# A change to a kernel

A Trainium2 kernel in raw Bass. Each change is traced through the code before it is run; then its result is given, and at the end why.

## The inputs

From the reference program:

~~~python
D_MODEL = 2048
BATCH = 1
SEQ = 256
DEPTH = 1
MEM_LEN = 256
RWKV_HEADS = 16
RWKV_HEAD_DIM = 64
RWKV_WIDTH = RWKV_HEADS * RWKV_HEAD_DIM
ATT_Q_HEADS = 16
ATT_KV_HEADS = 4
ATT_HEAD_DIM = 64
ATT_WIDTH = ATT_Q_HEADS * ATT_HEAD_DIM
ATT_KV_WIDTH = ATT_KV_HEADS * ATT_HEAD_DIM
MIX_WIDTH = RWKV_WIDTH + ATT_WIDTH
WINDOW = 128
BLOCK = 128
DECAY_RANK = 96
ICLR_RANK = 96
VRES_RANK = 64
GATE_RANK = 256
GN_EPS = 64e-5
RWKV_COLS = 3 * RWKV_WIDTH + 2 * DECAY_RANK + 2 * ICLR_RANK + GATE_RANK
IN_COLS = RWKV_COLS + ATT_WIDTH + 2 * ATT_KV_WIDTH
N_BUCKETS = 32
MAX_DISTANCE = 128
XATT_HEADS = 4
XATT_HEAD_DIM = 128
XATT_WIDTH = XATT_HEADS * XATT_HEAD_DIM
N_GROUPS = 4
EXPERTS_PER_GROUP = 8
TOP_K = 2
D_EXPERT = 512
EPS = 1e-6
NEG_INF = -1e30
kernel_name = "hymba_rwkv7_swa_hmoe_encoder"
~~~

The reference program's inputs, by name, type and shape:

~~~text
x: float32 [1, 256, 2048]
mem: float32 [1, 256, 2048]
w_in: float32 [1, 2048, 5248]
shift_prev: float32 [1, 3712]
shift_next: float32 [1, 3712]
decay_w0: float32 [1, 2, 1024]
decay_w2: float32 [1, 2, 96, 1024]
iclr_a0: float32 [1, 2, 1024]
iclr_a2: float32 [1, 2, 96, 1024]
gate_w2: float32 [1, 256, 1024]
vres_v0: float32 [0, 1024]
vres_w1: float32 [0, 1024, 64]
vres_w2: float32 [0, 64, 1024]
k_k: float32 [1, 1024]
k_a: float32 [1, 1024]
r_k: float32 [1, 1024]
ln_x_gain: float32 [1, 1024]
ln_x_bias: float32 [1, 1024]
att_sink: float32 [1, 16]
att_out_gain: float32 [1, 1024]
rel_bias_table: float32 [32, 16]
w_out: float32 [1, 2048, 2048]
norm_mix: float32 [1, 2048]
norm_xatt: float32 [1, 2048]
mem_norm: float32 [1, 2048]
xatt_wq: float32 [1, 2048, 512]
xatt_wk: float32 [1, 2048, 512]
xatt_wv: float32 [1, 2048, 512]
xatt_wo: float32 [1, 512, 2048]
norm_moe: float32 [1, 2048]
router_coarse_w: float32 [1, 2048, 4]
router_coarse_b: float32 [1, 4]
router_fine_w: float32 [1, 2048, 32]
router_fine_b: float32 [1, 4, 8]
expert_w_gate: float32 [1, 4, 8, 2048, 512]
expert_w_up: float32 [1, 4, 8, 2048, 512]
expert_w_down: float32 [1, 4, 8, 512, 2048]
final_norm: float32 [2048]
~~~

## The kernel

This version passes the check below. Parts that the changes do not touch are left out, as marked.

~~~python
import math
from contextlib import ExitStack
import numpy as np
import concourse.bass as bass
from concourse import mybir
F32 = mybir.dt.float32
I32 = mybir.dt.int32
ALU = mybir.AluOpType
ACT = mybir.ActivationFunctionType
AX = mybir.AxisListType
ds = bass.ds
P = 128
D, T, TB = 2048, 256, 2
# ... lines 14 to 17 left out
CH = 64
NCH = T // CH
AH = 16
BAND = 3 * P
XH, XD = 4, 128
NE, NG, EPG, F = 32, 4, 8, 512
# ... lines 24 to 29 left out
ID, BO, MK, SM, SU, ON, IO, TV, LT, HB, TH, IC = 0, 128, 256, 512, 768, 896, 1024, 1088, 1092, 1156, 1157, 1161
# ... lines 31 to 62 left out
class Chain:
    def __init__(self, eng, sem):
        self.eng, self.sem, self.base, self.n = eng, sem, 0, 0
    def add(self, ins):
        ins.then_inc(self.sem, 1)
        self.n += 1
    def sync(self):
        self.eng.wait_ge(self.sem, self.base + self.n)
    def link(self, ins):
        self.add(ins)
        self.sync()
    def enter(self, i, per):
        self.before = self.base + self.n
# ... lines 76 to 83 left out
def encoder(nc, a, out):
    with ExitStack() as ctx:
# ... lines 86 to 89 left out
        ring = sb("ring", [P, 3, SLOT])
# ... lines 91 to 95 left out
        aa = rest[:, 24 * T:40 * T].rearrange("p (z c t) -> p z c t", z=2, t=T)
# ... lines 97 to 105 left out
        ps = ctx.enter_context(nc.psum_tensor("ps", [P, 8, 512], F32))
        ident = cst[:, ID:ID + P]
# ... lines 108 to 143 left out
        GG = early[:, 0:2048].rearrange("p (g e i m t) -> p g e i m t", g=4, e=2, i=2, m=2)
        GB, GK = GG[:, :, :, 0], GG[:, :, :, 1]
        XB = early[:, 2048:3072].rearrange("p (g e n) -> p g e n", g=4, e=2)
        X = early[:, 3072:4096].rearrange("p (g m e n) -> p g m e n", g=4, m=2, e=2)
        PRN = [early[:, o:o + 1536].rearrange("p (g e k n) -> p g e k n", g=4, e=2, k=3) for o in (4096, 5632)]
        TT = early[:, 7168:7424].rearrange("p (g n) -> p g n", g=4)
        AR = late[:, 0:1024].rearrange("p (z m t) -> p z m t", z=2, m=2)
        BT = late[:, 1024:1536].rearrange("p (z t) -> p z t", z=2)
        KT = late[:, 1536:2048].rearrange("p (z t) -> p z t", z=2)
        BKh = late[:, 2048:3072].rearrange("p (m z t) -> p m z t", m=2, z=2)
        NB = late[:, 3072:4608].rearrange("p (g n) -> p g n", g=4)
# ... lines 155 to 223 left out
        ya_tr ya_ev rw_sq rw_n2 rw_bonus_in rw_bon rw_q rw_exp rw_prep rw_n2e rw_y0e rw_gram rw_mask rw_gnow rw_v0 rw_sums rw_pv rw_kv rw_x0
        rw_x0ev rw_pt rw_pte rw_rh rw_tte rw_r1 rw_xf rw_xe rw_y0 rw_s rw_se rw_ys rw_yp
# ... lines 226 to 228 left out
        S = {n: sem(n) for n in names}
# ... lines 230 to 408 left out
        def _(pool):
# ... lines 410 to 435 left out
            for n in range(4 * CT):
                pool.wait_ge(S["rw_mask"], n + 1)
                pool.tensor_tensor(PRN[1][:, n % 4, :, 1, :], GB[:, n % 4, :, 0, :], eye, ALU.add).then_inc(S["rw_r1"], 1)
            pool.wait_ge(S["rw_tte"], 4 * CT)
# ... lines 440 to 453 left out
            pool.memset(xg, 0.0).then_inc(S["zeroed"], 1)
            pool.wait_ge(S["zeroed"], 5)
            pool.wait_ge(S["h_out"], 16 * TB)
            def gather():
                pool.indirect_dma_start(xg, None, h_dram.ap(), bass.IndirectOffsetOnAxis(sidx[:, 0:1], 0),
                                        bounds_check=T - 1, oob_is_err=False).then_inc(S["gathered"], 16)
            pool.wait_ge(S["r_cnt"], 1)
            pool.wait_ge(S["m_tr"], 1)
            gather()
            pool.wait_ge(S["r_cntv"], 1)
            blocks = pool.value_load(nblk[0:1, 0:1], min_val=1, max_val=T // CAP)
            with pool.Fori(0, blocks) as b:
                def following(duo, first=False):
                    pool.wait_ge(S["gathered"], 16 * duo + 16)
                    pool.sem_inc(S["pool_step"], 1)
                    pool.wait_ge(S["r_cnt"], duo + 2)
                    pool.wait_ge(S["m_tr"], 4 * duo + 5)
                    pool.sem_inc(S["pool_step"], 1)
                    if first:
                        pool.wait_ge(S["w_part"], 7 * b + 7)
                        pool.sem_inc(S["pool_step"], 1)
                        pool.memset(xg, 0.0).then_inc(S["zeroed"], 1)
                        pool.wait_ge(S["zeroed"], b + 6)
                        pool.sem_inc(S["pool_step"], 1)
                    gather()
                following(b * (NE // 2), first=True)
                with pool.Fori(1, NE // 2) as d:
                    following(b * (NE // 2) + d)
            pool.wait_ge(S["gathered"], blocks * (8 * NE) + 16)
        def stat(n, k):
            return st[:, n * 6 + 2 * k:n * 6 + 2 * k + 2]
# ... lines 485 to 490 stand in the diff
            ac = Chain(act, S["act_chain"])
            A = nc.scalar.activation
            act.dma_start(cst[:], a["cst"]).then_inc(S["cst_in"], 16)
            rows(act, 0)
            def log_and_exp():
                nc.scalar.add_instruction(mybir.InstLoadActFuncSet(name=nc.get_next_instruction_name(), act_func_set_id=LOG_EXP_SET))
            log_and_exp()
            eps = dprm[:, 38:39]
            def squares(n, ready, value):
                src, junk = NORMS[n][0], NORMS[n][1]
                act.wait_ge(ready, value)
                for b in range(TB):
                    A(junk[:, b, :], src[:, b, :], ACT.Square, accum_out=stat(n, 0)[:, b:b + 1]).then_inc(S["sq_done"], 1)
            def std(n, turn_, ready, value, width=D):
                act.wait_ge(S[ready], value)
                A(stat(n, 2), stat(n, 0), ACT.Ln, scale=1.0 / width, bias=eps).then_inc(S["ln_done"], 1)
                act.wait_ge(S["ln_done"], 2 + turn_)
                A(stat(n, 2), stat(n, 2), ACT.Exp, scale=-0.5).then_inc(S["std_done"], 1)
            def turned(n):
                dst, g = NORMS[n][3], NORMS[n][4]
                for k in range(2, KD, 4):
                    act.wait_ge(S["hn_tr"], KD // 2 * n + k // 2 + 1)
                    for c in (k, k + 1):
                        src = ps[:, k // 2, T * (c % 2):T * (c % 2) + T]
                        ins = A(dst[:, c, :], src, ACT.Copy, scale=prm[:, g + c:g + c + 1])
                    ins.then_inc(S["hn_ev_a"], 1)
            for b in range(TB):
                act.wait_ge(S[f"x_in{b}"], 16)
                A(tokB[:, b, :], tokA[:, b, :], ACT.Square, accum_out=stat(0, 0)[:, b:b + 1]).then_inc(S["sq_done"], 1)
                act.wait_ge(S["sq_done"], b + 1)
# ... lines 521 to 525 left out
            def tile_raw(m, n, rows_):
# ... lines 527 to 529 left out
                A(raw[0:rows_, n % 2, 1:T + 1], ps[0:rows_, m % 2, 0:T], ACT.Copy).then_inc(S["tile_ev"], 1)
            def lora_out(c):
                act.wait_ge(S["lora_mm"], c + 1)
                for z in range(2):
                    A(sw[:, z, c, :], ps[:, 2 + z, 0:T], ACT.Sigmoid, bias=prm[:, P_W0 + 8 * z + c:P_W0 + 8 * z + c + 1])
                    A(aa[:, z, c, :], ps[:, 4 + z, 0:T], ACT.Sigmoid, bias=prm[:, P_A0 + 8 * z + c:P_A0 + 8 * z + c + 1])
                A(gg[:, c, :], ps[:, 6, 0:T], ACT.Copy).then_inc(S["lora_ev"], 1)
# ... lines 537 to 543 left out
            for m in range(6, 18):
                act.wait_ge(S["tile_mm"], m)
                src = ps[:, (m - 1) % 2, 0:T]
                if m < 8:
                    A(kx[0:64, m - 6, 0, :], src[0:64], ACT.Copy)
                    A(kx[64:128, m - 6, 1, :], src[64:128], ACT.Copy).then_inc(S["tile_ev"], 1)
                elif m < 10:
                    A(vtok[:, m - 8, :], src, ACT.Copy).then_inc(S["tile_ev"], 1)
                else:
                    A(qT[:, m - 10, :], src, ACT.Copy).then_inc(S["tile_ev"], 1)
# ... lines 554 to 557 left out
            def pt_out(i):
# ... lines 559 to 561 left out
                A(probT[:, i % 2].rearrange("p e b q -> p (e b q)"), ps[:, 6 + i % 2, :], ACT.Copy).then_inc(S["pt_ev"], 1)
# ... lines 563 to 570 left out
            gam = exps[:, 0:8]
            def exponential(p, n, now=False):
                if n == 0:
                    act.wait_ge(S["rw_q"], p + 1)
                if n == 3 and not now:
                    act.wait_ge(S["rw_gnow"], p)
                if n == 0 and not now:
                    act.wait_ge(S["rw_prep"], p)
                if n in (3, 7):
                    q = slice(0, 3) if n == 3 else slice(5, 8)
                    A(gam[:, q], exps[:, 16:19] if n == 3 else exps[:, 28:31], ACT.Exp, scale=-C0).then_inc(S["rw_exp"], 1)
# ... lines 582 to 591 left out
                A(VAR, VAR, ACT.Ln).then_inc(S["rw_std"], 1)
                act.wait_ge(S["rw_std"], 2 * p + 1)
                A(VAR, VAR, ACT.Exp, scale=-0.5).then_inc(S["rw_std"], 1)
            for j in range(24):
                tile_raw(17 + j, 5 + j, P)
                if 1 <= j <= 16:
                    pt_out(j - 1)
                if j < 16:
                    exp_scores(j)
                if j == 17:
                    act.wait_ge(S["sc_sum"], 17)
                    A(skt, skt, ACT.Exp).then_inc(S["ya_sq"], 1)
                if j == 18:
                    act.wait_ge(S["ya_done"], 18)
                    for b in range(TB):
                        A(yajunk[:, b, :], ya[:, b, :], ACT.Square, accum_out=stat(4, 0)[:, b:b + 1]).then_inc(S["ya_sq"], 1)
                if j == 20:
                    for n in range(8):
                        exponential(0, n, now=True)
                    std(4, 1, "ya_sq", 3, C)
                if j == 21:
                    key_norm(0)
            for c in range(CT):
                act.wait_ge(S["ya_tr"], c // 2 * 2 + 2)
                A(yaT[:, c, :], ps[:, 2 + c // 2, T * (c % 2):T * (c % 2) + T], ACT.Copy,
                  scale=prm[:, P_AG + c:P_AG + c + 1]).then_inc(S["ya_ev"], 1)
            def pair_(p, first, last, next_):
                if first:
                    act.wait_ge(S["zeroed"], 4)
                    for n in range(8):
                        exponential(1, n)
                if not last:
                    key_norm(p + 1)
# ... lines 625 to 631 stand in the diff
                        continue
# ... lines 633 to 639 stand in the diff
                    act.wait_ge(S["rw_xf"], 4 * p + g + 1)
                    A(X[:, g].rearrange("p m e n -> p e m n"), ps[:, 2 * g:2 * g + 2, 0:P].rearrange("p e (m n) -> p e m n", m=2),
                      ACT.Copy).then_inc(S["rw_xe"], 1)
                for i in range(3):
                    for z in range(2):
                        act.wait_ge(S["rw_s"], 6 * p + 2 * i + z + 1)
                        A(SS[:, z, i % 2, :], ps[:, S_BANK[i % 2] + 2 * z, T:T + CH], ACT.Copy).then_inc(S["rw_se"], 1)
                if next_:
                    for n in range(8):
                        exponential(p + 2, n)
            pair_(0, True, False, True)
            with act.Fori(0, CT - 3) as i:
                pair_(i + 1, False, False, True)
            pair_(CT - 2, False, False, False)
            pair_(CT - 1, False, True, False)
            head_std(CT - 1)
            squares(1, S["mem_in"], 16)
            std(1, 2, "sq_done", 4)
            turned(1)
            squares(2, S["op_add"], 8)
            std(2, 3, "sq_done", 6)
            for f in range(4):
                act.wait_ge(S["xk_mm"], f + 1)
                A(kxT[:, f, :], ps[:, f, 0:T], ACT.Copy).then_inc(S["xk_ev"], 1)
            for b in range(TB):
                act.wait_ge(S["xk_mm"], 5 + b)
                A(vx[:, b, :], ps[:, 4 + b, :], ACT.Copy).then_inc(S["xk_ev"], 1)
            turned(2)
            def queries(f):
                act.wait_ge(S["xk_mm"], 7 + f)
                A(qxT[:, f, :], ps[:, f % 2, 0:T], ACT.Copy).then_inc(S["xk_ev"], 1)
            def exp_head(h):
                act.wait_ge(S["xs_max"], h + 1)
# ... lines 673 to 676 left out
            def head_turned(h):
                act.wait_ge(S["xs_tr"], h + 1)
                A(xpT[:, h].rearrange("p b t -> p (b t)"), ps[:, 4 + h % 2, :], ACT.Copy).then_inc(S["xs_trev"], 1)
            def head_out(h):
                act.wait_ge(S["xo_mm"], h + 1)
                A(oT[:, h, :], ps[:, 6 + h % 2, 0:T], ACT.Copy).then_inc(S["xo_ev"], 1)
# ... lines 683 to 699 left out
            def rows_turned(n, c0=0):
# ... lines 701 to 703 left out
                A(hnT[:, k:k + 4 - c0, P * b:P * b + P], src, ACT.Copy).then_inc(S["r_ev"], 1)
# ... lines 705 to 717 left out
            ac.link(A(rt[:, 100:108].rearrange("p (b n) -> p b n", b=2), rt[:, 100:108].rearrange("p (b n) -> p b n", b=2), ACT.Exp))
# ... lines 719 to 721 left out
            with act.Fori(0, blocks) as b:
# ... lines 723 to 725 left out
                def table(d):
                    duo = b * (NE // 2) + d
                    act.wait_ge(S["r_tab"], duo + 1)
                    for e in range(2):
                        for h in range(2):
                            ins = A(tab[CAP * h:CAP * h + CAP, ds(2 * d + e, 1)].rearrange("p o v -> p (o v)"),
                                    ps[CAP * e:CAP * e + CAP, 6, 3 * e:3 * e + 3], ACT.Copy)
                    ins.then_inc(S["r_tabok"], 1)
                def turned_rows(j, duo):
                    act.wait_ge(S["r_oht"], duo + 1)
                    act.wait_ge(S["comb"], 4 * j + 4)
                    for e in range(2):
                        for h in range(2):
                            ins = A(OHT[CAP * h:CAP * h + CAP, e], ps[CAP * e:CAP * e + CAP, 7, 0:T], ACT.Copy)
                    ins.then_inc(S["r_ohtok"], 1)
                def job(d, i, first=False, last=False):
# ... lines 742 to 747 left out
                    if i and not last:
# ... lines 749 to 755 left out
                    A(ysb[:, 0:F], ps[:, 4, :], ACT.Copy).then_inc(S["m_ya"], 1)
                    if last:
# ... lines 758 to 763 left out
                        A(ysb[:, F:2 * F], ps[:, 5, :], ACT.Copy).then_inc(S["m_yv"], 1)
# ... lines 765 to 772 left out
                job(NE // 2 - 1, 1, last=True)
# ... lines 774 to 786 left out
            def scaled(t, h):
                A(fin_part(t, h, 0), gained[:, t, F * h:F * h + F], ACT.Copy, scale=stat(5, 2)[:, t:t + 1]).then_inc(S["fin_a"], 1)
# ... lines 789 to 796 left out
        def _(dve):
# ... lines 798 to 831 left out
            dc.link(V.tensor_tensor(dprm[:, 0:30], prm[:, P_SP:P_SP + 30], prm[:, P_SN:P_SN + 30], ALU.add))
            dc.link(V.tensor_scalar(dprm[:, 0:30], dprm[:, 0:30], -1.0, 1.0, ALU.mult, ALU.add))
            dc.link(V.tensor_scalar(dprm[:, 30:38], prm[:, P_KA:P_KA + 8], -1.0, 1.0, ALU.mult, ALU.add))
            def shift(m, n, dst, col, rows_, scratch):
                dve.wait_ge(S["tile_ev"], m + 1)
                r, o = raw[0:rows_, n % 2], scratch[0:rows_, n % 2]
                dc.link(V.tensor_scalar(o, r[:, 1:T + 1], dprm[0:rows_, col:col + 1], None, ALU.mult))
                dc.link(V.scalar_tensor_tensor(o, r[:, 0:T], prm[0:rows_, P_SP + col:P_SP + col + 1], o, ALU.mult, ALU.add))
# ... lines 840 to 851 left out
            def biased(i):
# ... lines 853 to 861 left out
                last = BAND - 1 - (P if qb == 0 else 0)
                keys = slice(last, last - T if last >= T else None, -1)
# ... lines 864 to 866 left out
                dc.link(V.tensor_reduce(negm[:, qb, hs], pr, AX.X, ALU.max))
                dc.link(V.tensor_tensor(negm[:, qb, hs], negm[:, qb, hs], sinkb[:, hs], ALU.max))
# ... lines 869 to 883 left out
            dc.link(V.tensor_tensor(den, den, skt, ALU.add))
            dc.link(V.reciprocal(den, den))
# ... lines 886 to 889 left out
            gam, gam_now = exps[:, 0:8], exps[:, 8:16]
# ... lines 891 to 893 left out
            def tile_of(arr, p):
                return arr[:, ds(p, 1), :].rearrange("p o t -> p (o t)")
# ... lines 896 to 898 left out
            def keys(p):
                dc.link(V.tensor_scalar(ew[:, KKR], tile_of(rkv, p + 8), of(P_KK, p), None, ALU.mult))
                V.tensor_tensor(ew[:, SQ], ew[:, KKR], ew[:, KKR], ALU.mult).then_inc(S["rw_sq"], 1)
            def sums(p, z):
                dc.add(V.tensor_tensor_scan(ew[:, CS0 + z], cst[:, SM:SM + T], tile_of(sw[:, z], p), 0.0, ALU.mult, ALU.add))
# ... lines 904 to 911 left out
                    q = ew[:, (Q0, CS1)[z]].rearrange("p (c t) -> p c t", c=NCH)
                    dc.add(V.tensor_tensor(q, ew[:, CS0 + z].rearrange("p (c t) -> p c t", c=NCH), thb, ALU.subtract))
                dc.add(V.tensor_tensor(exps[:, 16:19], th[:, 0:3], th[:, 1:4], ALU.add))
                dc.add(V.tensor_tensor(exps[:, 28:31], th[:, 4:7], th[:, 5:8], ALU.add))
            def before(p):
                dc.sync()
                dc.add(V.tensor_tensor(ew[:, QA], ew[:, Q0], tile_of(sw[:, 0], p), ALU.subtract))
                V.tensor_tensor(ew[:, Q1], tile_of(sw[:, 1], p), ew[:, CS1], ALU.subtract).then_inc(S["rw_q"], 1)
            def scaled_keys(p, part):
                dc.sync()
                for z in range(2):
                    if part == 0:
                        dc.add(V.tensor_scalar(ew[:, KD0 + z], tile_of(aa[:, z], p), of(P_KA, p), dprm[:, ds(p + 30, 1)], ALU.mult, ALU.add))
                    else:
                        dc.add(V.tensor_tensor(ew[:, KD0 + z], ew[:, KD0 + z], tile_of(rkv, p + 8), ALU.mult))
            def bonus_terms(p):
                dc.sync()
                dc.link(V.tensor_tensor(ew[:, BON], ew[:, KD0], ew[:, KD1], ALU.add))
                V.scalar_tensor_tensor(ew[:, BON], ew[:, BON], of(P_RK, p), tile_of(rkv, p), ALU.mult, ALU.mult).then_inc(S["rw_bonus_in"], 1)
            def square_sums(src):
                V.tensor_scalar(ew[:, SQ], src, 1e-24, None, ALU.max).then_inc(S["rw_n2e"], 1)
            def bonus(p, src):
                dc.add(V.tensor_tensor(ew[:, BON], src, tile_of(rkv, p + 16), ALU.mult))
            def key_norms(p):
                dve.wait_ge(S["rw_nrm"], 2 * p + 2)
            def unit_keys():
                dc.sync()
                dc.add(V.tensor_tensor(ew[:, KKR], ew[:, KKR], ew[:, SQ], ALU.mult))
            def products_ar(p, z):
                dve.wait_ge(S["rw_exp"], 2 * p + z + 1)
                dc.sync()
# ... lines 943 to 962 stand in the diff
                V.tensor_tensor(DSQ, DEV, DEV, ALU.mult).then_inc(S["rw_dsq"], 1)
            def variance(src):
                V.tensor_scalar(VAR, src, 1.0 / 64, GN_EPS, ALU.mult, ALU.add).then_inc(S["rw_vare"], 1)
            def inverse_std(p):
                dve.wait_ge(S["rw_std"], 2 * p + 2)
            def normed_head(p):
                dc.sync()
                dc.link(V.tensor_tensor(DEV, DEV, VAR, ALU.mult))
                dc.add(V.tensor_scalar(DEV, DEV, of(P_LG, p), of(P_LB, p), ALU.mult, ALU.add))
            def gated(p):
                dc.sync()
                dc.link(V.tensor_tensor(DEV, DEV, BNS, ALU.add))
                V.tensor_tensor(tile_of(gg, p), DEV, tile_of(gg, p), ALU.mult).then_inc(S["rw_out"], 1)
            def quotients(p):
                dve.wait_ge(S["rw_exp"], 2 * p)
                for z in range(2):
                    sums(p, z)
                middles()
                about()
                before(p)
            def mask(p, g):
                z = g // 2
                mk = cst[:, MK + P * z:MK + P * z + P].unsqueeze(1).unsqueeze(1).broadcast_to([P, 2, 2, P])
                dve.wait_ge(S["rw_gram"], 4 * p + g + 1)
                V.tensor_tensor(GG[:, g].rearrange("p e i m t -> p e i (m t)"),
                                ps[:, 2 * g:2 * g + 2, 0:T].rearrange("p e (i n) -> p e i n", i=2), mk, ALU.mult).then_inc(S["rw_mask"], 1)
            def pair_(p, first, last, next_):
                for g in range(3):
                    mask(p, g)
                dve.wait_ge(S["rw_sums"], p + 1)
                if not first:
                    deviation(p - 1, ps[:, 6, T:2 * T])
                if not last:
                    square_sums(ps[:, 7, T:2 * T])
                mask(p, 3)
                dc.add(V.tensor_copy(RH.rearrange("p (z b) t -> p z (b t)", z=2), AR[:, :, 1, :]))
                if not last:
                    for part in range(2):
                        scaled_keys(p + 1, part)
                if next_:
                    quotients(p + 2)
                dve.wait_ge(S["rw_pt"], 24 * p + 8)
                if not first:
                    variance(ps[:, 7, T:2 * T])
                V.tensor_copy(PRN[0][:, 3].rearrange("p e k n -> p e (k n)"), ps[:, 6:8, 0:3 * CH]).then_inc(S["rw_pv"], 1)
                if not last:
                    key_norms(p + 1)
# ... lines 1010 to 1016 stand in the diff
                    gated(p - 1)
                dc.add(V.tensor_copy(BNS, ew[:, BON]))
                if not last:
# ... lines 1020 to 1026 stand in the diff
                    dve.wait_ge(S["rw_rh"], 4 * p + g + 1)
                    if g == 3 and not last:
                        bonus(p + 1, ps[:, 5, T:2 * T])
                    rh = RH[:, g, :].rearrange("p (c t) -> p c t", c=2)
                    dc.add(V.tensor_tensor(rh, rh, ps[:, 2 * g:2 * g + 2, P:P + CH], ALU.add))
# ... lines 1032 to 1044 stand in the diff
                dc.link(V.tensor_tensor(Yp[:, CH:T], Yp[:, CH:T], ps[:, 5, T + CH:2 * T], ALU.add))
                V.tensor_tensor(Yp[:, 0:T - CH], Yp[:, 0:T - CH], ps[:, 7, T:2 * T - CH], ALU.add).then_inc(S["rw_yp"], 1)
            projected(19)
            keys(0)
            for z in range(2):
                sums(0, z)
            middles()
            about()
            before(0)
            projected(20)
            dve.wait_ge(S["std_done"], 1)
            for b in range(TB):
                V.tensor_scalar(ya[:, b, :], ya[:, b, :], stat(4, 2)[:, b:b + 1], None, ALU.mult).then_inc(S["ya_hn"], 1)
            projected(21)
            dve.wait_ge(S["rw_n2"], 1)
            square_sums(ps[:, 7, 0:T])
            for part in range(2):
                scaled_keys(0, part)
            bonus_terms(0)
            projected(22)
            key_norms(0)
# ... lines 1066 to 1077 stand in the diff
            dve.sem_inc(S["rw_prep"], 1)
            projected(23)
            for n in range(4):
                dve.wait_ge(S["v_tr"], n + 1)
                V.tensor_copy(Vtok[:, n % 2, F * (n // 2):F * (n // 2) + F], ps[:, 6 + n % 2, :]).then_inc(S["v_ev"], 1)
            keys(1)
            quotients(1)
            pair_(0, True, False, True)
            PER = 41
            with dve.Fori(0, CT - 3) as i:
                dc.enter(i, PER)
                pair_(i + 1, False, False, True)
                dc.leave(PER, CT - 3)
            pair_(CT - 2, False, False, False)
            pair_(CT - 1, False, True, False)
            dve.wait_ge(S["rw_mu"], 1)
            deviation(CT - 1, ps[:, 7, 0:T])
            dve.wait_ge(S["rw_var"], 1)
            variance(ps[:, 7, T:2 * T])
            inverse_std(CT - 1)
            normed_head(CT - 1)
            gated(CT - 1)
            normed(1)
            dve.wait_ge(S["x2_in"], 16)
            for n in range(8):
                b, q = n % 2, slice(F * (n // 2), F * (n // 2) + F)
                dve.wait_ge(S["op_mm"], n + 1)
                V.tensor_tensor(tokA[:, b, q], tokA[:, b, q], ps[:, n, :], ALU.add).then_inc(S["op_add"], 1)
            turned(1)
            normed(2)
            turned(2)
            for h in range(XH):
                dve.wait_ge(S["xs_mm"], h + 1)
                m_ = exps[:, 8 + 2 * h:10 + 2 * h]
                dc.link(V.tensor_reduce(m_, ps[:, 2 + h % 2, :].rearrange("p (b m) -> p b m", b=2), AX.X, ALU.max))
# ... lines 1113 to 1115 left out
                dc.link(V.reciprocal(dn, dn))
# ... lines 1117 to 1147 left out
            def ranks(x, n, pairs, out_):
# ... lines 1149 to 1156 left out
                dc.link(V.tensor_reduce(out_, pairs, AX.X, ALU.add))
# ... lines 1158 to 1162 left out
            dc.link(V.tensor_scalar(goh, rank[:, :, 0:NG], 0.0, None, ALU.is_equal))
# ... lines 1164 to 1167 left out
            dc.link(V.tensor_reduce(fs, t32.rearrange("p b (g x) -> p b x g", g=NG), AX.X, ALU.add))
# ... lines 1169 to 1171 left out
            dc.link(V.tensor_scalar(both, rank, 2.0, None, ALU.is_lt))
# ... lines 1173 to 1191 left out
            dc.link(V.tensor_reduce(f2, two, AX.X, ALU.add))
# ... lines 1193 to 1198 left out
            dc.link(V.tensor_tensor(pos, ps[:, 1, 0:2 * NE].rearrange("p (b n) -> p b n", b=2), free, ALU.add))
# ... lines 1200 to 1206 left out
            dc.link(V.tensor_reduce(cnt[:, 4:5], ps[:, 3, 0:NE], AX.X, ALU.max))
            dc.link(V.tensor_tensor(cnt[:, 0:4], cnt[:, 4:5].broadcast_to([P, 4]), cst[:, TH:TH + 4], ALU.is_gt))
            dc.link(V.tensor_reduce(cnt[:, 5:6], cnt[:, 0:4], AX.X, ALU.add))
# ... lines 1210 to 1220 left out
            dc.link(V.tensor_tensor(w1, w1, pg, ALU.mult))
            dc.link(V.reciprocal(w1, w1))
            dc.link(V.tensor_tensor(w1, w1, stat(3, 2).unsqueeze(2), ALU.mult))
            dc.link(V.tensor_tensor(w2, w1, ex, ALU.mult))
# ... lines 1225 to 1250 left out
            with dve.Fori(0, blocks) as b:
# ... lines 1252 to 1257 left out
                def job(d, i, first=False, last=False):
                    duo = b * (NE // 2) + d
                    j = b * NE + 2 * d + i
                    if i and not last:
                        picked(duo + 1)
                    if last:
# ... lines 1264 to 1271 left out
                    if not first and not last:
# ... lines 1273 to 1278 left out
                    if not first and not last:
                        add_rows(j - 1, 2, COMB_BANK)
                        add_rows(j - 1, 3, COMB_BANK)
                    if last:
                        dc.link(V.tensor_scalar(pos, pos, -float(CAP), None, ALU.add))
# ... lines 1284 to 1292 left out
                    if last:
# ... lines 1294 to 1300 left out
                    if i and not last:
# ... lines 1302 to 1309 left out
                job(NE // 2 - 1, 1, last=True)
# ... lines 1311 to 1327 left out
        def _(pe):
            mm = nc.tensor.matmul
            tr = nc.tensor.transpose
# ... lines 1331 to 1336 left out
            def turn(n):
                src = NORMS[n][2]
                for k in range(KD):
                    for b in range(TB):
                        o = T * (k % 2) + P * b
                        ins = tr(ps[:, k // 2, o:o + P], src[:, b, P * k:P * k + P], ident)
# ... lines 1343 to 1346 left out
            def first_turn(b, k):
                o = T * (k % 2) + P * b
                return tr(ps[:, k // 2, o:o + P], tokB[:, b, P * k:P * k + P], ident)
# ... lines 1350 to 1355 left out
            for i in range(2):
                tr(ps[:, 7, P * i:P * i + P], praw[:, i, :], ident)
            for j in range(3):
                ins = tr(ps[:, 7, 208 + 2 * j:210 + 2 * j], plow[:, j:j + 4 * DR - 2:3], ident[0:2, 0:2])
# ... lines 1360 to 1439 left out
            def turn_p(i):
# ... lines 1441 to 1443 left out
                for e in range(2):
                    for b in range(TB):
                        o = P * (2 * e + b)
                        ins = tr(ps[:, 6 + i % 2, o:o + P], prob[:, i % 2, e, P * b:P * b + P], ident)
# ... lines 1448 to 1482 left out
            for c in range(CT):
                for b in range(TB):
                    o = T * (c % 2) + P * b
                    ins = tr(ps[:, 2 + c // 2, o:o + P], ya[:, b, P * c:P * c + P], ident)
                ins.then_inc(S["ya_tr"], 1)
            def v_turn(n):
                b = n % 2
                if n < 2:
                    pe.wait_ge(S["rw_prep"], 1)
# ... lines 1492 to 1494 left out
                for c in range(4):
                    ins = tr(ps[:, 6 + b, P * c:P * c + P], rkv[:, 16 + 4 * (n // 2) + c, P * b:P * b + P], ident)
# ... lines 1497 to 1501 left out
            def pair_(p, first, last):
                pe.wait_ge(S["rw_prep"], p + 1)
                for g in range(4):
# ... lines 1505 to 1511 left out
                    if g == 0 and not first:
                        pe.wait_ge(S["rw_y0e"], p)
                    if g == 2 and not first:
                        pe.wait_ge(S["rw_yp"], p)
                    for i, keys_ in enumerate((BT, KT)):
                        for c in range(2):
                            t = slice(P * b + CH * c, P * b + CH * c + CH)
                            for e in range(2):
                                q = half_of(e)
                                ins = mm(ps[half_of(c), 2 * g + e, P * i:P * i + P], keys_[q, z, t], AR[q, z, :, t], start=True, stop=True)
                    ins.then_inc(S["rw_gram"], 1)
                if not first:
                    ins = mm(ps[:, 6, T:2 * T], ones2, Yp, start=True, stop=True)
                if not last:
                    pe.wait_ge(S["rw_sq"], p + 2)
                    ins = mm(ps[:, 7, T:2 * T], ones2, ew[:, SQ], start=True, stop=True)
                ins.then_inc(S["rw_sums"], 1)
                def value(q, b, e):
                    return Vtok[q, b, P * p + CH * e:P * p + CH * e + CH]
                def tiles():
                    return [(e, r, half_of(r), half_of(r ^ e)) for e in range(2) for r in range(2)]
                def turned_keys(g):
                    z, b = g // 2, g % 2
                    pe.wait_ge(S["rw_v0"], 4 * p + g + 1)
                    for e, r, q, o in tiles():
                        f, t = half_of(e), P * b + CH * r
                        ins = mm(ps[o, 2 * g + e, CH:P], AR[f, z, 0, t:t + CH], ident[f, f], start=True, stop=True)
                    ins.then_inc(S["rw_x0"], 1)
                for g in range(4):
                    z, b = g // 2, g % 2
                    pe.wait_ge(S["rw_mask"], 4 * p + g + 1)
# ... lines 1543 to 1551 stand in the diff
                turned_keys(3)
                for n in range(24):
                    l, g = n // 4, n % 4
                    src = PRN[l % 2]
                    if l == 0:
                        pe.wait_ge(S["rw_x0ev"], 4 * p + g + 1)
                        for e, r, q, _ in tiles():
                            nt = NB[q, g, CH * e:CH * e + CH]
                            mm(ps[q, 2 * g + e, P:P + CH], GB[q, g, e, 0, :], nt, start=True, stop=True)
                        for e, r, q, _ in tiles():
                            nt = NB[q, g, CH * e:CH * e + CH]
                            ins = mm(ps[q, 2 * g + e, 0:CH], nt, GB[q, g, e, 0, :], start=True, stop=True)
                        ins.then_inc(S["rw_pt"], 1)
                        continue
                    if n == 11:
                        pe.wait_ge(S["rw_pv"], p + 1)
                    else:
                        pe.wait_ge(S["rw_pte"], 23 * p + (n - 3 if n < 11 else n - 4))
                    if l < 5:
                        for e, r, q, o in tiles():
                            mm(ps[o, 2 * g + e, P:P + CH], src[q, g, e, 0, :], src[q, g, e, 2, :], start=True, stop=True)
                    if l == 1:
                        pe.wait_ge(S["rw_r1"], 4 * p + g + 1)
                    lo = 0 if l < 4 else 1
                    for e, r, q, o in tiles():
                        mm(ps[o, 2 * g + e, CH * lo:P], src[q, g, e, 2, :], src[q, g, e, lo:2, :].rearrange("p k n -> p (k n)"),
                           start=True, stop=False)
                    for e, r, q, o in tiles():
                        ins = mm(ps[o, 2 * g + e, CH:P], ident[q, q], src[q, g, e, 1, :], start=False, stop=True)
# ... lines 1581 to 1586 stand in the diff
                    for e, r, q, o in tiles():
                        ins = mm(ps[o, 2 * g + e, 0:P], PRN[0][q, g, e, 1, :], XB[q, g, e, :], start=True, stop=True)
                    ins.then_inc(S["rw_xf"], 1)
                for g in range(4):
                    c = 1 - g % 2
                    pe.wait_ge(S["rw_xe"], 4 * p + g + 1)
                    for h in range(2):
                        q = half_of(h)
                        for e in range(2):
                            mm(ps[half_of(e), 2 * g + h, P:P + CH], X[q, g, 1, e, :], GB[q, g, e, 1, :], start=True, stop=True)
                    q = half_of(c)
                    for e in range(2):
                        ins = mm(ps[half_of(e), 2 * g + c, 0:CH], X[q, g, 1, e, :], NB[q, g, P + CH * e:P + CH * e + CH],
                                 start=True, stop=True)
                    if g == 2 and not last:
                        pe.wait_ge(S["rw_bonus_in"], p + 2)
                        ins = mm(ps[:, 5, T:2 * T], ones2, ew[:, BON], start=True, stop=True)
                    ins.then_inc(S["rw_rh"], 1)
                for b in range(TB):
                    pe.wait_ge(S["rw_tte"], 4 * p + b + 1)
                    for z in range(2):
                        g = 2 * z + b
                        for h in range(2):
                            q = half_of(h)
                            for e in range(2):
                                mm(ps[half_of(e), 2 * b + h, T:T + CH], X[q, g, 0, e, :], GB[q, g, e, 1, :], start=z == 0, stop=False)
                        for h in range(2):
                            q = half_of(h)
                            for e in range(2):
                                ins = mm(ps[half_of(e), 2 * b + h, T:T + CH], value(q, b, e), GK[q, g, e, 1, :], start=False, stop=z == 1)
                    ins.then_inc(S["rw_y0"], 1)
                pe.wait_ge(S["rw_tte"], 4 * p + 4)
                def chunk(i, z):
                    c = i if z == 0 else 3 - i
                    return c, 2 * z + c // 2, c % 2
                def inputs(i):
                    for z in range(2):
                        c, g, h = chunk(i, z)
                        q = half_of(h)
                        for e in range(2):
                            mm(ps[half_of(e), S_BANK[i % 2] + 2 * z, T:T + CH], NB[q, g, P + CH * e:P + CH * e + CH], X[q, g, 0, e, :],
                               start=True, stop=False)
                        for e in range(2):
                            ins = mm(ps[half_of(e), S_BANK[i % 2] + 2 * z, T:T + CH], NB[q, g, T + CH * e:T + CH * e + CH], value(q, g % 2, e),
# ... lines 1631 to 1716 left out
            def head_turn(h):
# ... lines 1718 to 1720 left out
                for m in range(TB):
                    for b in range(TB):
                        o = T * m + P * b
                        ins = tr(ps[:, 4 + h % 2, o:o + P], xp[:, h, b, P * m:P * m + P], ident)
# ... lines 1725 to 1757 left out
            def row_turn(n):
# ... lines 1759 to 1764 left out
                for i in range(4):
                    o = F * (n // 2) + P * i
                    bank = TR_BANK[n] + (n == 7 and i >= 2)
                    ins = tr(ps[:, bank, P * i:P * i + P], tokA[:, b, o:o + P], ident)
# ... lines 1769 to 1813 left out
            def stay_warm(n):
                for _ in range(WARM_ROUTE[n]):
                    mm(ps[:, 5, 0:T], ident, cst[:, ID:ID + T], start=True, stop=True)
            for _ in range(SMALL):
                mm(ps[0:32, 5, 0:1], ident[:, 0:32], ident[:, 0:1], start=True, stop=True)
# ... lines 1819 to 1828 left out
            def turn(duo, i):
# ... lines 1830 to 1832 left out
                for k in range(4 * i, 4 * i + 4):
                    ins = tr(ps[:, 2 + i % 2, P * (k % 4):P * (k % 4) + P], xg[:, P * k:P * k + P], ident)
# ... lines 1835 to 1874 left out
            with pe.Fori(0, blocks) as b:
                def job(quad, r, first=False, last=False):
# ... lines 1877 to 1917 left out
                    if last:
# ... lines 1919 to 1930 left out
                    for q in range(4):
                        if last and q == 2:
# ... lines 1933 to 1942 left out
                    if i == 0:
                        pe.wait_ge(S["r_cnt"], duo + 1)
                        for t in range(TB):
                            ins = tr(ps[:, 7, P * t:P * t + P], OH[:, t].rearrange("p e c -> p (e c)"), ident)
                        ins.then_inc(S["r_oht"], 1)
                    if not first and not last:
# ... lines 1949 to 1952 left out
                    pe.wait_ge(S["r_tabok"], duo + 1 if first or i == 0 or last else duo + 2)
                    pe.wait_ge(S["m_hg"], j + 2)
                    pe.wait_ge(S["m_hT"], j + 1)
                    for c in range(2):
                        ins = tr(ps[:, 6, P * c:P * c + P], hg[:, c:T:2], ident)
                    ins.then_inc(S["m_htr"], 1)
                    if not first and not last:
# ... lines 1960 to 1966 left out
                    for n in range(2):
                        if n == 1 and not first and not last:
# ... lines 1969 to 1973 left out
                        for k in range(4):
                            if last and (n, k) == (1, 2):
# ... lines 1976 to 1984 left out
                    if last:
# ... lines 1986 to 2003 left out
                for r in range(4):
                    job(NE // 4 - 1, r, last=r == 3)
# ... lines 2006 to 2026 left out
~~~

## The check

Each version is built for the chip and then run in the instruction-level simulator with its race detector on. The run must end, and the outputs must be finite and agree with the reference within bounds. A version can fail by a data race, a semaphore race, a deadlock, NaN or inf, wrong values, a read of memory that it has not written, or a refusal by the build. The simulator fills memory that was never written with NaN and refuses most reads of bytes that still belong to an earlier tile. The race detector takes semaphore waits and drains, with what follows from them, as order. Queue order serves between TensorE's matmuls and transposes, except in the row-tile case below; on another engine it does not order a compute instruction's write after an earlier compute instruction's read, whatever the distance. It also counts as data races, when nothing orders them, two engines on one PSUM bank and 32-partition quadrant, reads included; two matmuls from different row tiles of one tiling mode into one bank and quadrant; and two Pool instructions in which different Q7 cores both read or both write the same 16 partitions, the cores being counted from each operand's start partition. A wait on an engine's compute instruction covers its earlier compute instructions. Most reads of SBUF or PSUM bytes last written under another tensor's name are refused, padding included.

## Change 1, to the kernel above

~~~diff
--- before.py
+++ after.py
@@ -485,6 +485,7 @@
         NORMS = [(tokA, tokB, tokB, hnT, P_MIX), (memtok, tokB, memtok, memT, P_MEM),
                  (tokA, tokB, tokB, hnT, P_XATT)]
         S_BANK = (4, 0)
+        KEYS_AT = (16, 17, 22, 23)
         WO_BANK, TR_BANK = (0, 1, 2, 3, 4, 5, 0, 1), (0, 1, 2, 3, 4, 5, 2, 3)
         @block.scalar
         def _(act):
@@ -625,7 +626,7 @@
                 for g in range(4):
                     act.wait_ge(S["rw_x0"], 4 * p + g + 1)
                     A(XB[:, g], ps[:, 2 * g:2 * g + 2, 0:P], ACT.Copy)
-                    A(NB[:, g], ps[:, 2 * g, P:F], ACT.Copy).then_inc(S["rw_x0ev"], 1)
+                    A(NB[:, g, 0:P], ps[:, 2 * g, P:T], ACT.Copy).then_inc(S["rw_x0ev"], 1)
                 for n in range(24):
                     l, g = n // 4, n % 4
                     if n == 7:
@@ -633,7 +634,10 @@
                     act.wait_ge(S["rw_pt"], 24 * p + n + 1)
                     k = (slice(0, 3, 2), slice(0, 3), slice(0, 3), slice(0, 3), slice(1, 3), slice(1, 2))[l]
                     got = ps[:, 2 * g:2 * g + 2, 0:3 * CH].rearrange("p e (k n) -> p e k n", k=3)
-                    A(PRN[(l + 1) % 2][:, g, :, k], got[:, :, k], ACT.Copy).then_inc(S["rw_pte"], 1)
+                    ins = A(PRN[(l + 1) % 2][:, g, :, k], got[:, :, k], ACT.Copy)
+                    if n in KEYS_AT:
+                        ins = A(NB[:, g, P:F - P], ps[:, 2 * g, T:F], ACT.Copy)
+                    ins.then_inc(S["rw_pte"], 1)
                     if n == 9 and not first:
                         head_std(p - 1)
                 for g in range(4):
@@ -943,20 +947,21 @@
                 er, ea = (E_R0, E_A0) if z == 0 else (E_R1, E_A1)
                 dc.add(V.scalar_tensor_tensor(AR[:, z, 0, :], ew[:, KKR], -1.0, ew[:, ea], ALU.mult, ALU.mult))
                 dc.add(V.tensor_tensor(AR[:, z, 1, :], tile_of(rkv, p), ew[:, er], ALU.mult))
-            def products_bk(p, z):
+            def products_bk(p, z, signal=True):
                 eb = E_B0 if z == 0 else E_B1
                 dc.add(V.tensor_tensor(BT[:, z, :], ew[:, KKR], ew[:, eb], ALU.mult))
                 dc.link(V.tensor_tensor(KT[:, z, :], ew[:, KD0 + z], ew[:, eb], ALU.mult))
-                dc.link(V.tensor_tensor(BT[:, z, :], BT[:, z, :], tile_of(aa[:, z], p), ALU.mult))
-            def products_out(z, signal=True):
+                ins = V.tensor_tensor(BT[:, z, :], BT[:, z, :], tile_of(aa[:, z], p), ALU.mult)
+                if z == 1 and signal:
+                    ins.then_inc(S["rw_prep"], 1)
+                else:
+                    dc.link(ins)
+            def products_out(z):
                 gb = gam[:, 4 * z:4 * z + 4].unsqueeze(2).broadcast_to([P, NCH, CH])
                 for m, src in ((0, BT), (1, KT)):
                     ins = V.tensor_tensor(BKh[:, m, z, :].rearrange("p (c t) -> p c t", c=NCH),
                                           src[:, z, :].rearrange("p (c t) -> p c t", c=NCH), gb, ALU.mult)
-                    if z == 1 and m == 1 and signal:
-                        ins.then_inc(S["rw_prep"], 1)
-                    else:
-                        dc.add(ins)
+                    dc.add(ins)
             def deviation(p, src):
                 dve.wait_ge(S["rw_yp"], p + 1)
                 dc.link(V.scalar_tensor_tensor(DEV, src, -1.0 / 64, Yp, ALU.mult, ALU.add))
@@ -1010,7 +1015,6 @@
                     unit_keys()
                     products_ar(p + 1, 0)
                     products_bk(p + 1, 0)
-                    products_out(0)
                 if not first:
                     inverse_std(p - 1)
                     normed_head(p - 1)
@@ -1020,7 +1024,6 @@
                     bonus_terms(p + 1)
                     products_ar(p + 1, 1)
                     products_bk(p + 1, 1)
-                    products_out(1)
                 dve.wait_ge(S["rw_gnow"], p + 1)
                 for g in range(4):
                     z, b = g // 2, g % 2
@@ -1032,13 +1035,16 @@
                     c = 1 - b
                     V.scalar_tensor_tensor(TT[:, g, :], cst[:, IC:IC + CH], gam_now[:, 4 * z + 1 + b:4 * z + 2 + b],
                                            ps[:, 2 * g + c, 0:CH], ALU.mult, ALU.add).then_inc(S["rw_tte"], 1)
-                if not last:
-                    dve.wait_ge(S["rw_tte"], 4 * p + 4)
-                    V.tensor_copy(gam_now, gam).then_inc(S["rw_gnow"], 1)
                 dve.wait_ge(S["rw_y0"], 2 * p + 2)
                 V.tensor_copy(Yp.rearrange("p (c t) -> p c t", c=NCH), ps[:, 0:4, T:T + CH]).then_inc(S["rw_y0e"], 1)
                 if next_:
                     keys(p + 2)
+                if not last:
+                    dve.wait_ge(S["rw_prep"], p + 2)
+                    for z in range(2):
+                        products_out(z)
+                    dve.wait_ge(S["rw_tte"], 4 * p + 4)
+                    V.tensor_copy(gam_now, gam).then_inc(S["rw_gnow"], 1)
                 dc.sync()
                 dve.wait_ge(S["rw_y0e"], p + 1)
                 dve.wait_ge(S["rw_ys"], 6 * p + 6)
@@ -1066,12 +1072,12 @@
             unit_keys()
             for z in range(2):
                 products_ar(0, z)
-                products_bk(0, z)
+                products_bk(0, z, signal=False)
             dc.sync()
             V.tensor_copy(gam_now, gam).then_inc(S["rw_gnow"], 1)
             dve.wait_ge(S["rw_gnow"], 1)
             for z in range(2):
-                products_out(z, signal=False)
+                products_out(z)
             dve.wait_ge(S["rw_bon"], 1)
             bonus(0, ps[:, 7, 0:T])
             dc.sync()
@@ -1543,9 +1549,7 @@
                     for e, r, q, _ in tiles():
                         mm(ps[q, 2 * g, P + CH * e:P + CH * e + CH], GB[q, g, e, 0, :], ident[q, q], start=True, stop=True)
                     for e, r, q, o in tiles():
-                        mm(ps[o, 2 * g + e, 0:CH], GK[q, g, e, 0, :], value(q, b, e), start=True, stop=True)
-                    for m in range(2):
-                        ins = tr(ps[:, 2 * g, T + P * m:T + P * m + P], BKh[:, m, z, P * b:P * b + P], ident)
+                        ins = mm(ps[o, 2 * g + e, 0:CH], GK[q, g, e, 0, :], value(q, b, e), start=True, stop=True)
                     ins.then_inc(S["rw_v0"], 1)
                     if g >= 1:
                         turned_keys(g - 1)
@@ -1581,6 +1585,10 @@
                     if n == 7 and not first:
                         pe.wait_ge(S["rw_dsq"], p)
                         ins = mm(ps[:, 7, T:2 * T], ones2, DSQ, start=True, stop=True)
+                    if n in KEYS_AT:
+                        z, b = g // 2, g % 2
+                        for m in range(2):
+                            ins = tr(ps[:, 2 * g, T + P * m:T + P * m + P], BKh[:, m, z, P * b:P * b + P], ident)
                     ins.then_inc(S["rw_pt"], 1)
                 for g in range(4):
                     pe.wait_ge(S["rw_pte"], 23 * p + 19 + g + 1)
~~~

### Trace

1. Hunks in order.
- `KEYS_AT = (16, 17, 22, 23)`: a new Python tuple.
- ACT `pair_`: the x0 copy shrinks to `NB[:, g, 0:P]` from bank 2g, columns P:T.
- ACT n loop: for n in KEYS_AT a second copy moves bank 2g, columns T:F, to `NB[:, g, P:F - P]`, and `rw_pte` moves to it.
- DVE `products_bk`: the last BT write for z=1 signals `rw_prep`. `products_out` now uses only `dc.add`.
- DVE `pair_`: both `products_out` calls and the `gam_now` copy move behind `keys(p + 2)`, after the `rw_y0` wait. A wait on `rw_prep`, p+2, is added.
- DVE preamble: `signal=False` moves from `products_out` to `products_bk`.
- PE value phase: the two transposes of BKh go, and `rw_v0` sits on the last value matmul.
- PE n loop: the transposes come back at n in KEYS_AT, before the `rw_pt` increment.

2. Index map. n=16 is l=4, g=0; 17 is l=4, g=1; 22 is l=5, g=2; 23 is l=5, g=3. Each g occurs once, so banks 0, 2, 4, 6 get columns 256:512. F - P is 384, so `NB[:, g, 128:384]` has 256 columns, as does `ps[:, 2 * g, 256:512]`. NB has 1536/4 = 384 columns per g. m=0 lands in NB 128:256 and m=1 in 256:384, which is where `NB[q, g, P + CH * e...]` and `NB[q, g, T + CH * e...]` read. The operands are ACT from PSUM to SBUF and a PE transpose SBUF to PSUM in F32, the kinds used before. The layout closes.

3. Is NB 128:384 complete before its readers? The n=3 result goes through `rw_pv`, so a pair gives 23 `rw_pte` increments; the increment of n>=4 brings the count to 23p+n. The added copies are therefore under counts 16, 17, 22, 23. PE waits `23 * p + 19 + g + 1`, that is 23p+20 to 23p+23 for g=0 to 3, before the XF matmuls. All reads of NB above column 128 (the TT matmuls after `rw_xe`, and `inputs`) are later in the PE queue than the wait for 23p+23. The l=0 reads use `CH * e` below 128 only, written by the shortened copy under `rw_x0ev`. The first ACT instruction at n=16 has lost its own increment, but the wait on the second covers it. Closed.

4. Can PE write a bank ACT still reads? After n=16 PE does 17, 18, 19 on banks 2 to 7. n=20 returns to banks 0 and 1 and waits `n - 4` = 16, the count raised by the added copy; n=21 waits 17. XF for g=2 and 3 waits 22 and 23. Columns T:T+CH of banks 0 to 3 (y0) and S_BANK banks 4, 6, 0, 2 come after 23. On DVE, the masks are over, and PE's n=11 wait on `rw_pv` covers the reads of banks 6 and 7 by `variance` and the PRN copy. No bank overlap remains.

5. Does n=23 overwrite `ps[:, 6, T:2 * T]`, the sum that `deviation(p - 1)` reads? At n=7 PE waits `rw_dsq` p, signalled by the DSQ write after that read. For the first pair that sum is not written. The new place is later than the old one, so this closes. Bonus sits in bank 5 and the variance sum in bank 7, both odd.

6. Row tiles and accumulation at n=16. The tile matmuls write `ps[o, 2 * g + e, ...]` with 64-row tiles; the transposes use all 128 rows, a different tiling mode, so the check's rule on row tiles of one mode does not apply, and queue order serves. The PSUM page of the Trainium skill says a starting matmul clears the written-bits of the whole bank for its quadrants. The only group open there ends with `start=False, stop=True` before the transposes, and XF opens with `start=True`. Nothing is lost.

7. Does removing the transposes from the value phase expose something? `rw_v0` now follows the last value matmul. `turned_keys` writes bank 2g+e from row tile `half_of(e)`, while value matmuls used row tile `half_of(r)`, so for one bank and quadrant the row tiles can differ; the `rw_v0` wait still separates them, and by the skill's TensorE page matmuls complete in program order, so the last one covers the rest. Within bank 2g, the nt matmuls and the e=0 value matmuls both take row q to quadrants q. Closed.

8. Is BKh ready for pair p+1's transposes? `products_out` runs in DVE's pair p, while `rw_prep` p+2 is raised earlier, so `rw_prep` no longer covers BKh. But PE in pair p+1 waits `rw_mask` 4(p+1)+g+1 before the value matmuls, and those masks are DVE instructions behind `products_out`. A wait on a compute instruction covers that engine's earlier compute instructions. For pair 0 the preamble's `sem_inc(rw_prep)` follows `dc.sync()`. Closed.

9. Is BKh overwritten too soon? DVE writes BKh for p+1 after waiting `rw_y0` 2p+2. PE's y0 matmuls come after n=23, the last BKh read of pair p. Closed. Only the views of `late` up to NB are printed; an alias of BKh in a left-out line cannot be judged.

10. Is `rw_prep` still a sound signal? PE needs AR, BT, KT; the signalling instruction is the last BT write, later than all of them, with KT linked. ACT's `exponential(p + 2, 0)` waits p+2 to overwrite the E buffers; all E reads precede it in DVE. `products_out` itself waits p+2 for BT z=1: the preamble gives 1, pair 0 gives 2, and so on. The last pair raises nothing and waits for nothing. In the preamble `signal=False` takes `dc.link`, so `products_out(z)` has its BT. Closed.

11. gam. `products_out` reads `gam` for p+1; ACT rewrites it in `exponential(p + 2, 3)` behind `rw_gnow` p+2, raised by the copy that now follows `products_out`. That wait covers its reads. The first pair: `exponential(1, 0)` waits `rw_prep` 1, after the preamble's `products_out`. `gam_now` is rewritten after `rw_tte` 4p+4, so its readers are finished.

12. Same-engine reuse of BT and KT: the next `products_bk` comes after the `dc.sync()` at the pair's end and in `products_ar`, which count the four added `dc.add`s. So write-after-read is ordered.

13. PER = 41. z=1 of `products_bk` loses one increment (BT last), and `products_out` for z=1,m=1 gains one. The net is 0, so the loop constant holds, also with the `first`/`last` pairs outside the loop.

14. Deadlock? DVE's `gam_now` copy now waits on `rw_y0`, needing PE, which needs `rw_tte` of the same pair (raised before). ACT waits for `rw_gnow` p+2 only after its `rw_s` loop; the printed PE path to `rw_s` needs `rw_tte`, not `rw_gnow`. `quotients(p + 2)` needs `rw_exp` 2p+4, from the end of ACT's pair p-1. No cycle in the printed lines.

15. Weighing. The riskiest new access is the late read of BKh, no longer covered by `rw_prep`; `rw_mask` orders it after the writes and `rw_y0` orders the next writes after it. The bank reuse at n=20 to 23 is closed by the `n - 4` counts. No fault was found; a pass is forecast, with the remaining doubt in left-out lines.

Verdict before the run: it passes the check (chance of passing: 90 in 100).

### Result

The version passed the check. It also gave the right result on a Trainium2 chip.

## Why change 1 passed

A near version failed with a data race:

~~~text
RaceCondition: Single-core race (core 0)
READ(ring) without proper synchronization with prior op WRITE(ring) which is DVE instruction #271, but this READ is only synchronized with DVE instructions through #264.
Prior Instruction I-2561 : DVE TensorTensor wait:S[dve_chain]>=157 out=[dt.float32@ring_set+18432:[[24576, 128], [1, 256]]] in=[dt.float32@ring_set+17408:[[24576, 128], [1, 256]], dt.float32@exps_set:[[32, 128], [1, 4], [0, 64]]] op=AluOpType.mult  update:S[dve_chain]++1
[cut]
~~~

From that version to this one (the hunks that bear on the fault; 5 others are left out):

~~~diff
--- before.py
+++ after.py
@@ -951,18 +948,19 @@
                 dc.add(V.scalar_tensor_tensor(AR[:, z, 0, :], ew[:, KKR], -1.0, ew[:, ea], ALU.mult, ALU.mult))
                 dc.add(V.tensor_tensor(AR[:, z, 1, :], tile_of(rkv, p), ew[:, er], ALU.mult))
-            def products_bk(p, z):
+            def products_bk(p, z, signal=True):
                 eb = E_B0 if z == 0 else E_B1
                 dc.add(V.tensor_tensor(BT[:, z, :], ew[:, KKR], ew[:, eb], ALU.mult))
                 dc.link(V.tensor_tensor(KT[:, z, :], ew[:, KD0 + z], ew[:, eb], ALU.mult))
-                dc.link(V.tensor_tensor(BT[:, z, :], BT[:, z, :], tile_of(aa[:, z], p), ALU.mult))
-            def products_out(z, signal=True):
+                ins = V.tensor_tensor(BT[:, z, :], BT[:, z, :], tile_of(aa[:, z], p), ALU.mult)
+                if z == 1 and signal:
+                    ins.then_inc(S["rw_prep"], 1)
+                else:
+                    dc.link(ins)
+            def products_out(z):
                 gb = gam[:, 4 * z:4 * z + 4].unsqueeze(2).broadcast_to([P, NCH, CH])
                 for m, src in ((0, BT), (1, KT)):
                     ins = V.tensor_tensor(BKh[:, m, z, :].rearrange("p (c t) -> p c t", c=NCH),
                                           src[:, z, :].rearrange("p (c t) -> p c t", c=NCH), gb, ALU.mult)
-                    if z == 1 and m == 1 and signal:
-                        ins.then_inc(S["rw_prep"], 1)
-                    else:
-                        dc.add(ins)
+                    dc.add(ins)
             def deviation(p, src):
                 dve.wait_ge(S["rw_yp"], p + 1)
@@ -1018,5 +1016,4 @@
                     products_ar(p + 1, 0)
                     products_bk(p + 1, 0)
-                    products_out(0)
                 if not first:
                     inverse_std(p - 1)
@@ -1028,5 +1025,4 @@
                     products_ar(p + 1, 1)
                     products_bk(p + 1, 1)
-                    products_out(1)
                 dve.wait_ge(S["rw_gnow"], p + 1)
                 for g in range(4):
@@ -1040,11 +1036,14 @@
                     V.scalar_tensor_tensor(TT[:, g, :], cst[:, IC:IC + CH], gam_now[:, 4 * z + 1 + b:4 * z + 2 + b],
                                            ps[:, 2 * g + c, 0:CH], ALU.mult, ALU.add).then_inc(S["rw_tte"], 1)
-                if not last:
-                    dve.wait_ge(S["rw_tte"], 4 * p + 4)
-                    V.tensor_copy(gam_now, gam).then_inc(S["rw_gnow"], 1)
                 dve.wait_ge(S["rw_y0"], 2 * p + 2)
                 V.tensor_copy(Yp.rearrange("p (c t) -> p c t", c=NCH), ps[:, 0:4, T:T + CH]).then_inc(S["rw_y0e"], 1)
                 if next_:
                     keys(p + 2)
+                if not last:
+                    dve.wait_ge(S["rw_prep"], p + 2)
+                    for z in range(2):
+                        products_out(z)
+                    dve.wait_ge(S["rw_tte"], 4 * p + 4)
+                    V.tensor_copy(gam_now, gam).then_inc(S["rw_gnow"], 1)
                 dc.sync()
                 dve.wait_ge(S["rw_y0e"], p + 1)
@@ -1556,16 +1555,9 @@
                         turned_keys(g - 1)
                 turned_keys(3)
-                def turned_ahead(g0):
-                    for g in (g0, g0 + 1):
-                        z, b = g // 2, g % 2
-                        pe.wait_ge(S["rw_pte"], 23 * p + (16 if g0 == 0 else 20) + g)
-                        for m in range(2):
-                            ins = tr(ps[:, 2 * g, T + P * m:T + P * m + P], BKh[:, m, z, P * b:P * b + P], ident)
-                    ins.then_inc(S["rw_x0"], 1)
                 for n in range(24):
                     l, g = n // 4, n % 4
                     src = PRN[l % 2]
                     if l == 0:
-                        pe.wait_ge(S["rw_x0ev"], 6 * p + g + 1)
+                        pe.wait_ge(S["rw_x0ev"], 4 * p + g + 1)
                         for e, r, q, _ in tiles():
                             nt = NB[q, g, CH * e:CH * e + CH]
@@ -1594,7 +1586,9 @@
                         pe.wait_ge(S["rw_dsq"], p)
                         ins = mm(ps[:, 7, T:2 * T], ones2, DSQ, start=True, stop=True)
+                    if n in KEYS_AT:
+                        z, b = g // 2, g % 2
+                        for m in range(2):
+                            ins = tr(ps[:, 2 * g, T + P * m:T + P * m + P], BKh[:, m, z, P * b:P * b + P], ident)
                     ins.then_inc(S["rw_pt"], 1)
-                    if n in (19, 23):
-                        turned_ahead(0 if n == 19 else 2)
                 for g in range(4):
                     pe.wait_ge(S["rw_pte"], 23 * p + 19 + g + 1)
~~~

`BKh` is the fragile buffer: its transposes now run at n = 16, 17, 22 and 23, so it must stay intact long after `rw_mask`.

The near version also transposed late (`turned_ahead`, after n = 19 and 23). But its DVE `pair_(p)` still called `products_out(0)` right behind `products_bk(p + 1, 0)`, and so wrote pair p+1's keys while PE still had pair p's to read. The message's write reads `exps` through `[1, 4], [0, 64]` and lands 1024 elements past its input, as `BKh` m=0, z=0 lies past `BT` z=0. The reader is cut off; it is likely the first transpose of `turned_ahead(0)`. PE's last DVE wait before it is `rw_pv` at n = 11. From the `rw_pv` copy the DVE issues one `unit_keys`, two `products_ar` and three `products_bk` instructions, then this write: seven on, as #264 to #271.

Here both calls stand behind `dve.wait_ge(S["rw_y0"], 2 * p + 2)`. PE issues the y0 matmuls after n = 23, so that wait covers the transposes. The other direction holds through `rw_mask`: pair p+1's masks follow `products_out` on DVE. The check's rule that a wait on an engine's compute instruction covers its earlier compute instructions decides both.

The trace in hindsight. The forecast was right. Step 9 decided it: `rw_y0` 2p+2 orders the overwrite after the last transpose. Step 8 closes the opposite direction through `rw_mask`.

Step 14 is false at the first trip: "from the end of ACT's pair p-1". At p = 0, `quotients(2)` needs `rw_exp` 4, which `exponential(1, n)` raises under `if first:` at the head of ACT's pair 0; the absence of a cycle is unaffected.

Step 3 names the wrong result: ACT skips n = 7 (`if n == 7:`, `continue`), and the DVE copies that one under `rw_pv` after `rw_pt` 24p+8, so `rw_pte` reaches 23p+n only from n = 8 on, and 23p+n+1 for n up to 6. The counts the change rests on, 16, 17, 22 and 23, are unaffected. The other recounts in steps 3, 4 and 13 hold: 23 `rw_pte` per pair, `n - 4` = 16 at n = 20, and no net change to `PER`.

The pass settles for the simulator the alias doubt of step 9 and the left-out lines of step 14; the result on the chip was also right.

To carry over. When a compute instruction's read of a reused buffer is moved later, check that the next iteration's write is still ordered after it, as by a wait on a compute instruction the reading engine issues after the new place; here `rw_y0` does this, while the near version's `rw_pv` wait ordered only earlier DVE work.
